# A change to a kernel

A Trainium2 kernel in raw Bass. Each change is traced through the code before it is run; then its result is given, and at the end why.

## The inputs

From the reference program:

~~~python
D_MODEL = 1024
BATCH = 1
SEQ = 1024
DEPTH = 1
D_MIX = D_MODEL
D_SGU = D_MIX // 2
SGU_GROUPS = 4
SGU_GROUP_DIM = D_SGU // SGU_GROUPS
CHUNK = 128
N_HEADS = 8
HEAD_DIM = (D_MIX - D_SGU) // N_HEADS
N_KV_HEADS = 2
GQA_GROUP = N_HEADS // N_KV_HEADS
ROT_DIM = HEAD_DIM // 4
ROPE_THETA = 500000.0
IDX_HEADS = 8
IDX_DIM = 64
TOPK_MAX = 256
Q_BLOCK = 128
D_FF = 4 * D_MODEL
EPS = 1e-6
COL_SIZES = (D_SGU, D_SGU,
             N_HEADS * HEAD_DIM,
             N_KV_HEADS * HEAD_DIM,
             N_KV_HEADS * HEAD_DIM,
             IDX_HEADS * IDX_DIM,
             IDX_DIM,
             IDX_HEADS)
D_IN = sum(COL_SIZES)
_first_inputs = first_inputs
_narrow_inputs = first_inputs
RWKV_WIDTH = D_MODEL // 2
RWKV_HEAD = 64
RWKV_HEADS = RWKV_WIDTH // RWKV_HEAD
DECAY_LORA = 64
AAA_LORA = 64
GATE_LORA = 128
LNX_EPS = 64e-5
DECAY_SCALE = math.exp(-0.5)
SSM_WIDTH = D_MODEL // 2
SSM_GROUP = 16
SSM_GROUPS = SSM_WIDTH // SSM_GROUP
SSM_STATE = 64
def setup_inputs(seed=0):
    out = dict(first_inputs(seed))
    for name, value in second_inputs(seed + 1).items():
        if name != "x":
            out[name + "_2"] = value
    return out
def setup_inputs(seed=0):
    import zlib
    import numpy as np
    out = dict(_drawn_inputs(seed))
    spreads = {}
    factors = {}
    for name, (base, spread) in spreads.items():
        noise = np.random.default_rng([zlib.crc32(name.encode()), seed]).standard_normal(out[name].shape)
        drawn = base * np.exp(spread * noise) if base else spread * noise
        out[name] = __import__('jax').numpy.asarray(drawn.astype(out[name].dtype))
    for name, factor in factors.items():
        out[name] = (out[name] * factor).astype(out[name].dtype)
    return out
~~~

## The kernel

This version passes the check below. Parts that the changes do not touch are left out, as marked.

~~~python
from contextlib import ExitStack
import numpy as np
import concourse.bass as bass
from concourse import mybir
P = 128
S = 1024
D = 1024
HALF = 512
KT = D // P
NT = S // P
D_SGU = 512
HEADS = 8
HD = 64
# ... lines 14 to 59 left out
class Signal:
    def __init__(self, nc, ctx, name):
        self.sem = nc.alloc_semaphore(name) if ctx is None else ctx.enter_context(nc.semaphore(name))
        self.n = 0
    def at(self, count):
        return self.n + count
class Share:
    def __init__(self, of, base, every=1):
        self.sem, self.of, self.base, self.every = of.sem, of, base, every
    def at(self, count):
        return self.of.n + self.base + self.every * count
class Core:
    def __init__(self, nc, ctx, dram):
        self.nc, self.ctx, self.dram = nc, ctx, dram
# ... lines 74 to 81 left out
        self.setup = self.flag("setup_loaded")
        self.slab_loaded = [self.flag(f"slab_loaded_{i}") for i in range(RING)]
        self.slab_used = self.flag("slab_used")
        self.slab_high = self.flag("slab_high")
        self.slab_split = self.flag("slab_split")
        self.tile_high = self.flag("tile_high")
        self.tile_split = self.flag("tile_split")
        self.part_free = self.flag("part_free")
        self.acc_free = self.flag("acc_free")
        self.posted = self.flag("posted")
        self.sq_ready = self.flag("square_ready")
        self.odd_ready = self.flag("odd_square_ready")
        self.pair_summed = self.flag("square_pair_summed")
        self.sq_used = self.flag("square_used")
        self.root_ready = self.flag("root_ready")
        self.scale_ready = self.flag("scale_ready")
        self.scaled = self.flag("scaled")
        self.act_done = self.flag("act_done")
        self.dve_done = self.flag("dve_done")
        self.pool_done = self.flag("pool_done")
        self.pe_done = self.flag("pe_done")
        self.load_done = self.flag("load_done")
        self.store_done = self.flag("store_done")
    def sbuf(self, ctx, name, shape, dt=F32):
        n = self.names[name] = self.names.get(name, 0) + 1
        return ctx.enter_context(self.nc.sbuf_tensor(name if n == 1 else f"{name}_{n}", shape, dt))
# ... lines 108 to 120 left out
    def flag(self, name):
        if self.passing is None:
            return Signal(self.nc, self.ctx, name)
        self.passing.append(Signal(self.nc, None, name))
        return self.passing[-1]
# ... lines 126 to 135 left out
class Chain:
    def __init__(self, eng, of):
        self.eng, self.of, self.n = eng, of, of.n
    def step(self, ins):
        ins.then_inc(self.of.sem, 1)
        self.n += 1
        return self.n
    def wait(self, n=None):
        self.eng.wait_ge(self.of.sem, self.n if n is None else n)
    def __call__(self, ins):
        self.step(ins)
# ... lines 147 to 161 left out
    K.setup.n = 32
def split(dve, chain, x, high, low):
    sem, value = chain
# ... lines 165 to 184 left out
def dense(nc, K, weights, n_tiles, kg, kt, rhs, width, step, on="scalar", post=None, parts=None, to_split=None,
# ... lines 186 to 189 left out
    spans = [(lo, min(HALF, width - lo)) for lo in range(0, width, HALF)]
# ... lines 191 to 196 left out
    ahead, after = K.turn_of_ring()
# ... lines 198 to 207 left out
    with ExitStack() as ctx:
# ... lines 209 to 266 left out
        def drain(eng):
            def tile(i, j):
# ... lines 269 to 274 left out
                step(eng, acc(j), i * un + j, j % 2).then_inc(K.acc_free.sem, 1)
# ... lines 276 to 325 left out
def rms_norm(nc, K, ctx, src, tiles, out, gain, bias=None, add=None, size=None, eps="eps",
             side=None, store=None):
# ... lines 328 to 433 left out
def opening(nc, K, x, of, cos, sin, room, w_val):
    LATER = 2 * KT
    psum = K.psum
    with ExitStack() as ctx:
# ... lines 438 to 447 left out
        _, after = K.turn_of_ring()
        at = {}
        with nc.Block() as block:
# ... lines 451 to 490 left out
            def _(dve):
                c = Chain(dve, K.dve_done)
                def scale(t):
                    dve.wait_ge(K.root_ready.sem, root0 + 2)
                    c.step(dve.tensor_tensor(out=x[:, t, :], in0=x[:, t, :], in1=root, op=ALU.mult))
# ... lines 496 to 503 left out
                for k in range(KT):
# ... lines 505 to 508 left out
                    else:
                        dve.wait_ge(K.slab_used.sem, used0 + RING + k)
                        ins = dve.scalar_tensor_tensor(out=part, in0=w, scalar=silu_c[:, k:k + 1], in1=part,
# ... lines 512 to 516 left out
                c.step(dve.tensor_tensor(out=K.mod[:, 0:KT], in0=psum[:, 6, 0:KT], in1=K.col("b_ada", 0, KT), op=ALU.add))
# ... lines 518 to 522 left out
                for t in (0, 2, 4, 6, 7):
                    c.step(dve.tensor_scalar(x[:, t, :], x[:, t, :], K.mod[:, 8 + t:9 + t], K.mod[:, t:t + 1],
# ... lines 525 to 558 left out
def rotated_product(nc, K, x, parts, rot, cos, sin, room, val, w_idx, w_val):
# ... lines 560 to 564 left out
    ahead, after = K.turn_of_ring()
    assert ahead
    with ExitStack() as ctx:
# ... lines 568 to 576 left out
        swapped, times_sin, times_cos, rotated = (
            K.flag(n).sem for n in ("rot_swapped", "rot_times_sin", "rot_times_cos", "rotated"))
# ... lines 579 to 582 left out
        with nc.Block() as block:
# ... lines 584 to 646 left out
            def _(dve):
# ... lines 648 to 669 left out
                def add_mod(q):
# ... lines 671 to 675 left out
                    else:
                        dve.wait_ge(mod_added.sem, mod_added.n + q)
                        ins = dve.scalar_tensor_tensor(out=to, in0=slots[q % 4], scalar=weight, in1=to, op0=ALU.mult,
# ... lines 679 to 704 left out
def score_at(b):
    return P * (b * (b + 1) // 2)
SCORED = [7, 6, 5, 4, 3, 2]
SIGNED = 2
HALF_ULP = 2.0 ** -24 * (1 + 2.0 ** -20)
def index_scores(nc, K, rot, w_idx, score, bits):
    QI, KI, BANKS, RELUS = 5, 9, 4, 3
    steps = [(b, h) for b in SCORED for h in range(HEADS)]
    with ExitStack() as ctx:
        relu = K.sbuf(ctx, "relu_scores", [P, RELUS, S])
        scores_ready, relu_done, score_added, causal_done = (
            K.flag(n).sem for n in ("scores_ready", "relu_done", "score_added", "causal_done"))
        psum = K.psum
        def keys(bank, n):
            if n <= HALF:
                return psum[:, bank, 0:n]
            return psum[:, bank:bank + 2, :].rearrange("p b f -> p (b f)")[:, 0:n]
        with nc.Block() as block:
            @block.tensor
            def _(pe):
                for i, (b, h) in enumerate(steps):
                    if i >= BANKS:
                        pe.wait_ge(relu_done, i - BANKS + 1)
                    rows, n = slice((h % 2) * HD, (h % 2 + 1) * HD), (b + 1) * P
                    for lo in range(0, n, HALF):
                        w = min(HALF, n - lo)
                        mm = pe.matmul(psum[:, 2 * (i % BANKS) + lo // HALF, 0:w],
                                       rot[rows, QI + h // 2, b * P:(b + 1) * P], rot[rows, KI, lo:lo + w],
                                       start=True, stop=True)
                    mm.then_inc(scores_ready, 1)
            @block.scalar
            def _(act):
                for i, (b, h) in enumerate(steps):
                    act.wait_ge(scores_ready, i + 1)
                    if i >= RELUS:
                        act.wait_ge(score_added, i - RELUS + 1)
                    n = (b + 1) * P
                    act.activation(relu[:, i % RELUS, 0:n], keys(2 * (i % BANKS), n), ACT.Relu, scale=HD ** -0.5) \
                        .then_inc(relu_done, 1)
            @block.vector
            def _(dve):
                for i, (b, h) in enumerate(steps):
                    n = (b + 1) * P
                    s, w = score[:, score_at(b):score_at(b) + n], w_idx[:, b, h:h + 1]
                    dve.wait_ge(relu_done, i + 1)
                    if h == 0:
                        ins = dve.tensor_scalar(s, relu[:, i % RELUS, 0:n], w, None, op0=ALU.mult)
                    else:
                        dve.wait_ge(score_added, i)
                        ins = dve.scalar_tensor_tensor(out=s, in0=relu[:, i % RELUS, 0:n], scalar=w, in1=s,
                                                       op0=ALU.mult, op1=ALU.add)
                    ins.then_inc(score_added, 1)
            @block.gpsimd
            def _(pool):
                for bit in range(31):
                    pool.memset(bits[:, 0, bit:bit + 1], (2 << bit) - 1)
                    pool.memset(bits[:, 1, bit:bit + 1], 1 << bit)
                pool.memset(score[:, 0:score_at(2)], 0.0).then_inc(causal_done, 1)
                pool.wait_ge(causal_done, 1)
                for b in (0, 1):
                    own = score[:, score_at(b) + b * P:score_at(b + 1)]
                    pool.affine_select(out=own, in_=own, pattern=[[-1, P]], compare_op=ALU.is_ge, fill=NEVER,
                                       base=0, channel_multiplier=1).then_inc(causal_done, 1)
                for a, b in enumerate(SCORED):
                    pool.wait_ge(score_added, HEADS * (a + 1))
                    own = score[:, score_at(b) + b * P:score_at(b + 1)]
                    pool.affine_select(out=own, in_=own, pattern=[[-1, P]], compare_op=ALU.is_ge, fill=FAR,
                                       base=0, channel_multiplier=1).then_inc(causal_done, 1)
# ... lines 773 to 778 stand in the diff
    assert ahead
    with ExitStack() as ctx:
        def ints(name, shape):
            return K.sbuf(ctx, name, shape, I32)
        w_high = K.sbuf(ctx, "weight_high", [P, 2, KT * P], F32R)
        w_low = K.sbuf(ctx, "weight_low", [P, 2, KT * P], F32R)
        above = K.sbuf(ctx, "above", [P, 2, S], mybir.dt.uint8)
        signs = K.sbuf(ctx, "signs", [P, SIGNED, S], mybir.dt.bfloat16)
        count = K.sbuf(ctx, "count", [P, TILES])
        below = K.sbuf(ctx, "below_zero", [P, TILES])
        most, side, grow = (K.sbuf(ctx, n, [P, SIGNED]) for n in ("most_less", "side", "to_next"))
        take, sign, test, top = (ints(n, [P, TILES]) for n in ("bit_taken", "sign_bits", "test_bits", "top_bit"))
        step = ints("step_bits", [P, 31, TILES])
# ... lines 792 to 806 stand in the diff
            def _(sp):
                sp.dma_start(w[:], K.dram["w_spatial"]).then_inc(K.load_done.sem, 16)
                sp.dma_start(bias[:], K.dram["b_spatial"].broadcast_to([P, 4, P])).then_inc(K.load_done.sem, 16)
                for s in range(RING, slabs):
                    sp.wait_ge(K.slab_used.sem, used0 + s + 1)
                    sp.dma_start(K.ring[:, s % RING, :], K.dram["w_u"][s - RING]) \
                        .then_inc(K.slab_loaded[s % RING].sem, 16)
                prefetch(sp, K, after, used0, slabs)
            @block.tensor
            def _(pe):
                for s in range(RING):
                    pe.wait_ge(slab_split, s + 1)
                    for kk in range(PER):
                        k, cols = s * PER + kk, slice(kk * D_SGU, (kk + 1) * D_SGU)
                        for n in range(NT):
                            at = slice(n * P, (n + 1) * P)
                            for m, (x, v) in enumerate(((high, w_high), (high, w_low), (low, w_high))):
                                mm = pe.matmul(K.psum[:, n, :], x[:, k, at], v[:, s % 2, cols],
                                               start=(k == 0 and m == 0), stop=(k == KT - 1 and m == 2))
                    mm.then_inc(K.slab_used.sem, 1)
                def sum_mod():
                    pe.wait_ge(token_gelued, NT)
                    for n in range(4):
                        for t in range(KT):
                            mm = pe.matmul(K.psum[:, 7, n * KT + t:n * KT + t + 1], zu[:, n, t * P:(t + 1) * P],
                                           K.const("ones")[:, 0:1], start=True, stop=True)
                    mm.then_inc(K.pe_done.sem, 1)
                for t in range(4):
                    s = RING + t
                    if t == 1:
                        sum_mod()
                    pe.wait_ge(slab_split, s + 1)
                    pe.wait_ge(token_gelued, 2 * t + 2)
                    if t == 3:
                        pe.wait_ge(mod_made.sem, mod_made.n + 1)
                    for k in range(KT):
                        at = slice(k * P, (k + 1) * P)
                        for m, (v, x) in enumerate(((w_high, high), (w_high, low), (w_low, high))):
                            for h in range(2):
                                mm = pe.matmul(K.psum[:, 2 * t + h, :], v[:, s % 2, at],
                                               x[:, k, h * HALF:(h + 1) * HALF],
                                               start=(k == 0 and m == 0), stop=(k == KT - 1 and m == 2))
                    mm.then_inc(K.slab_used.sem, 1)
                pe.wait_ge(mask_made, 1)
                pe.wait_ge(normed, NT)
                for m in range(8):
                    g, h = m // 2, m % 2
                    pe.wait_ge(gate_gelued, m // 2 + 1)
                    for q in range(4):
                        mm = pe.matmul(K.psum[:, m, q * P:(q + 1) * P], zv[:, h * 4 + q, g * P:(g + 1) * P], w[:, g, :],
                                       start=True, stop=True)
                    mm.then_inc(mix_ready, 1)
            @block.scalar
            def _(act):
                def split_high(s):
                    slot = s % RING
                    if s >= 2:
                        act.wait_ge(K.slab_used.sem, used0 + RING + s - 1)
                    act.wait_ge(K.slab_loaded[slot].sem, loaded0[slot] + 16 * (s // RING + 1))
                    act.activation(w_high[:, s % 2, :], K.ring[:, slot, :], ACT.Copy).then_inc(slab_high, 1)
                def gelu_gate(t):
                    act.wait_ge(K.slab_used.sem, used0 + RING + RING + t + 1)
                    act.wait_ge(K.pe_done.sem, pe0 + 1)
                    act.activation(zu[:, t, :], K.psum[:, 2 * t:2 * t + 2, :].rearrange("p b f -> p (b f)"),
                                   ACT.Gelu_apprx_tanh).then_inc(gate_gelued, 1)
                def square(n):
                    act.wait_ge(token_gelued, n + 1)
                    if n:
                        act.wait_ge(squared, n)
                    for g in range(4):
                        ins = act.activation(scrap[:, g * P:(g + 1) * P], zv[:, n, g * P:(g + 1) * P], ACT.Square,
                                             accum_out=ms[:, n, g:g + 1])
                    ins.then_inc(squared, 1)
                def gelu(n):
                    act.activation(zv[:, n, :], K.psum[:, n, :], ACT.Gelu_apprx_tanh).then_inc(token_gelued, 1)
                def scale(n):
                    for g in range(4):
                        z = zv[:, n, g * P:(g + 1) * P]
                        ins = act.activation(z, z, ACT.Copy, scale=ms[:, n, g:g + 1])
                    ins.then_inc(normed, 1)
                def count_signs(i):
                    act.wait_ge(test_made, i + 1)
                    for j in range(SIGNED):
                        b = SCORED[j]
                        if i:
                            act.wait_ge(signs_counted, SIGNED * (i - 1) + j + 1)
                        act.activation(signs[:, j, 0:(b + 1) * P], score[:, score_at(b):score_at(b + 1)], ACT.Sign,
                                       scale=side[:, j:j + 1], bias=test[:, j:j + 1].bitcast(F32),
                                       accum_out=count[:, j:j + 1]).then_inc(signs_counted, 1)
                split_high(0)
                split_high(1)
                for i in range(31):
                    count_signs(i)
                    if i == 1:
                        split_high(2)
                    if i == 4:
                        split_high(3)
                    if i == 6:
                        split_high(4)
                    if i == 8:
                        act.wait_ge(K.slab_used.sem, used0 + RING + RING)
                        for n in range(4):
                            gelu(n)
                    if i == 9:
                        for n in range(4, NT):
                            gelu(n)
                    if i == 10:
                        split_high(5)
                    if 10 <= i < 18:
                        square(i - 10)
                    if i in (14, 17):
                        gelu_gate((i - 14) // 3)
                    if i in (15, 18):
                        split_high(6 + (i - 15) // 3)
                    if i == 18:
                        act.wait_ge(squared, NT)
                        act.activation(ms[:], ms[:], ACT.Sqrt, scale=1.0 / P, bias=K.col("eps")).then_inc(root_made, 1)
                    if 20 <= i < 24:
                        if i == 20:
                            act.wait_ge(inverted, 1)
                        scale(2 * (i - 20))
                        scale(2 * (i - 20) + 1)
                    if i in (24, 25):
# ... lines 930 to 939 stand in the diff
                                       in1=zu[:, g, h * HALF:(h + 1) * HALF], op=ALU.mult).then_inc(K.pool_done.sem, 1)
            @block.vector
            def _(dve):
                c = Chain(dve, K.dve_done)
                def split_low(s):
                    dve.wait_ge(slab_high, high0 + s + 1)
                    dve.tensor_tensor(out=w_low[:, s % 2, :], in0=K.ring[:, s % RING, :],
                                      in1=w_high[:, s % 2, :].bitcast(F32), op=ALU.subtract).then_inc(slab_split, 1)
                def add_bias(m):
                    g = m // 2
                    dve.wait_ge(mix_ready, m + 1)
                    if m >= 4:
                        dve.wait_ge(K.pool_done.sem, pool0 + m - 3)
                    dve.scalar_tensor_tensor(
                        out=mixed[:, m % 4, :].rearrange("p (n t) -> p n t", n=4),
                        in0=K.psum[:, m, :].rearrange("p (n t) -> p n t", n=4), scalar=K.col("g_sgu_v", g),
                        in1=bias[:, g:g + 1, :].broadcast_to([P, 4, P]), op0=ALU.mult, op1=ALU.add) \
                        .then_inc(mix_biased, 1)
                counted = [0, 0]
                def keys(j):
                    b = SCORED[j]
                    return score[:, score_at(b):score_at(b + 1)]
                def count_above(j, limit, op=ALU.is_ge):
                    if counted[j % 2]:
                        c.wait(counted[j % 2])
                    counted[j % 2] = c.step(dve.tensor_scalar(
# ... lines 966 to 976 stand in the diff
                                                           in1=found[:, cols], op0=ALU.logical_shift_left,
                                                           op1=ALU.bitwise_or))
                def next_test(cols, bit, added):
                    c.wait(added)
                    return c.step(dve.tensor_tensor(out=test[:, cols], in0=found[:, cols], in1=step[:, bit, cols],
                                                    op=ALU.bitwise_or))
                def add_mod_bias():
                    dve.wait_ge(K.pe_done.sem, pe0 + 1)
                    c(dve.tensor_tensor(out=K.mod[:, 16:48], in0=K.psum[:, 7, 0:32], in1=K.col("b_ada", 16, 32),
                                        op=ALU.add))
                    dve.scalar_tensor_tensor(out=K.mod[:, 32:40], in0=K.mod[:, 32:40], scalar=1.0,
                                             in1=K.col("g_pre_ffn", 0, 8), op0=ALU.add, op1=ALU.mult)
                    for first, gain in ((16, "g_post_mix"), (40, "g_post_ffn")):
                        ins = dve.tensor_tensor(out=K.mod[:, first:first + 8], in0=K.mod[:, first:first + 8],
                                                in1=K.col(gain, 0, 8), op=ALU.mult)
                    ins.then_inc(mod_made.sem, 1)
                split_low(0)
                split_low(1)
                for j in range(TILES):
                    count_above(j, 0.0)
                c.wait()
                c(dve.tensor_scalar(below[:], count[:], TOPK - 0.5, None, op0=ALU.is_lt))
                c(dve.tensor_copy(take[:], below[:]))
                c(dve.tensor_scalar(sign[:], take[:], 31, 31, op0=ALU.logical_shift_left, op1=ALU.arith_shift_right))
                c.step(dve.tensor_scalar(side[:], below[:, theirs], 2.0, -1.0, op0=ALU.mult, op1=ALU.add))
                for j in range(SIGNED):
                    limit = (SCORED[j] + 1) * P - 2 * TOPK + 1.0
                    c.step(dve.tensor_scalar(most[:, j:j + 1], below[:, j:j + 1], -2.0 * limit - 0.5, limit, op0=ALU.mult,
                                             op1=ALU.add))
                c(dve.tensor_scalar(top[:], sign[:], -(1 << 31), None, op0=ALU.bitwise_and))
                c.step(dve.tensor_copy(found[:, ours], top[:, ours]))
                c.step(dve.memset(found[:, theirs], 0))
                wide = [P, 31, TILES]
                c(dve.tensor_tensor(out=step[:], in0=bits[:, 0, :].unsqueeze(2).broadcast_to(wide),
# ... lines 1011 to 1022 stand in the diff
                        add_mod_bias()
                    if i == 20:
                        dve.wait_ge(root_made, 1)
                        dve.reciprocal(ms[:], ms[:]).then_inc(inverted, 1)
# ... lines 1027 to 1033 stand in the diff
                    theirs_taken = c.step(dve.tensor_tensor(out=take[:, theirs], in0=count[:, theirs], in1=most[:],
                                                            op=ALU.is_le))
                    added = add_bit(ours, bit, taken)
                    theirs_added = add_bit(theirs, bit, theirs_taken)
                    if bit:
                        tested = next_test(ours, bit - 1, added)
                        next_test(theirs, bit - 1, theirs_added)
                        c.wait()
                        dve.sem_inc(test_made, 1)
                c.wait()
                add_bias(6)
                add_bias(7)
                c(dve.tensor_tensor(out=found[:, theirs], in0=found[:, theirs], in1=top[:, theirs], op=ALU.bitwise_or))
                for j in range(SIGNED):
                    count_above(j, found[:, j:j + 1].bitcast(F32), ALU.is_gt)
                c(dve.scalar_tensor_tensor(out=grow[:], in0=found[:, theirs].bitcast(F32), scalar=-HALF_ULP, in1=side[:],
                                           op0=ALU.mult, op1=ALU.mult))
                c(dve.scalar_tensor_tensor(out=grow[:], in0=count[:, theirs], scalar=TOPK - 0.5, in1=grow[:],
                                           op0=ALU.is_ge, op1=ALU.mult))
                c(dve.tensor_tensor(out=found[:, theirs].bitcast(F32), in0=found[:, theirs].bitcast(F32), in1=grow[:],
                                    op=ALU.add))
                K.dve_done.n = c.n
    K.slab_high.n += slabs
    K.load_done.n += 32
    K.pool_done.n += 8
    K.pe_done.n += 1
    mod_made.n += 1
    K.slab_used.n += slabs
    for f in K.slab_loaded:
        f.n += 32
def attend(nc, K, rot, val, never, found, out, gated):
    Q, KK = 0, 4
    LOGITS, TURNED, VALUES = 0, 4, 6
    COPIES, SUMS = 4, 4
    order = SCORED + [1, 0]
    steps = [(b, u) for b in order for u in range(HEADS)]
    pairs = len(steps) // 2
    banks = [(i, half) for i, (b, _) in enumerate(steps) for half in range(1 if b < 4 else 2)]
    bank_of = {step: n for n, step in enumerate(banks)}
    last_bank = [max(n for n, (of, _) in enumerate(banks) if of == i) for i in range(len(steps))]
    with ExitStack() as ctx:
        logit = rot[:, 5:5 + COPIES, :]
        above = K.sbuf(ctx, "above", [P, S], mybir.dt.uint8)
        equal, rank = K.sbuf(ctx, "equal", [P, S]), K.sbuf(ctx, "rank", [P, S])
        count, need = K.sbuf(ctx, "count", [P, 1]), K.sbuf(ctx, "ties_needed", [P, 1])
        turned = K.sbuf(ctx, "p_turned_sbuf", [P, 2, NT, 2, 4, P])
        low = K.sbuf(ctx, "minus_max", [P, 2, HEADS])
        total = K.sbuf(ctx, "exp_sum", [P, SUMS, HEADS])
        y_t = K.sbuf(ctx, "y_by_feature", [P, 2, HALF])
        y = K.sbuf(ctx, "y_by_token", [P, 2, HEADS, HD])
        scrap = K.sbuf(ctx, "square_out", [P, HEADS * HD])
        ms = K.sbuf(ctx, "mean_square", [P, 2])
        power = K.sbuf(ctx, "power", [P, 1])
        (logits_ready, logits_masked, exp_done, p_turned, p_copied_even, p_copied_odd, pv_ready, y_evicted, y_by_token,
         sum_inverted, y_made, y_squared, mean_made, inverted, y_scaled, y_turned, y_stored, power_set) = (K.flag(n).sem for n in (
             "logits_ready", "logits_masked", "exp_done", "p_turned", "p_copied_even", "p_copied_odd", "pv_ready",
             "y_evicted", "y_by_token", "sum_inverted", "y_made", "y_squared", "y_mean_made", "y_inverted", "y_scaled",
             "y_turned", "y_stored", "power_set"))
        psum = K.psum
        p_copied = (p_copied_even, p_copied_odd)
        gated_squares = turned[:, 1].rearrange("p k g j t -> p (k g j t)").rearrange("p (t s) -> p t s", s=S)
        gated_root = rot[:, 9, :]
        gated_squared, gated_summed, gated_rooted, gated_normed = K.sq_ready, K.sq_used, K.root_ready, K.scaled
# ... lines 1097 to 1102 left out
        def turned_bank(n):
            i, half = banks[n]
            b, u = steps[i]
            k, width = 4 * half, min(4, b + 1 - 4 * half)
            return (turned[:, (i // HEADS) % 2, k:k + width, u % 2, u // 2, :],
                    psum[:, TURNED + n % 2, 0:width * P].rearrange("p (k t) -> p k t", t=P))
# ... lines 1109 to 1117 left out
        with nc.Block() as block:
# ... lines 1119 to 1207 left out
            def _(act):
                def exponentials(i):
# ... lines 1210 to 1214 left out
                    act.activation(logit[:, i % COPIES, 0:n], logit[:, i % COPIES, 0:n], ACT.Exp, scale=-1.0,
                                   bias=low[:, a % 2, u:u + 1], accum_out=total[:, a % SUMS, u:u + 1]) \
# ... lines 1217 to 1220 left out
                def mean_square(a):
# ... lines 1222 to 1224 left out
                    act.activation(scrap[:], y[:, a % 2].rearrange("p h d -> p (h d)"), ACT.Square,
                                   accum_out=ms[:, a % 2:a % 2 + 1]).then_inc(y_squared, 1)
# ... lines 1227 to 1229 left out
                act.activation(gated_root, psum[:, VALUES:VALUES + 2, :].rearrange("p b f -> p (b f)"), ACT.Ln,
                               scale=1.0 / D_SGU, bias=K.col("eps")).then_inc(gated_rooted.sem, 1)
# ... lines 1232 to 1245 left out
            def _(dve):
                c = Chain(dve, K.dve_done)
                selected = []
                def select(j, part):
                    s, n = never[:, score_at(SCORED[j]):score_at(SCORED[j] + 1)], (SCORED[j] + 1) * P
                    found_j, same, at = found[:, j:j + 1].bitcast(F32), equal[:, 0:n], rank[:, 0:n]
                    if part == 0:
                        c(dve.tensor_scalar(above[:, 0:n], s, found_j, None, op0=ALU.is_gt, op1=ALU.add,
                                            accum_out=count[:]))
                    if part == 1:
                        c(dve.tensor_scalar(same, s, found_j, None, op0=ALU.is_equal))
                    if part == 2:
                        c(dve.tensor_scalar(need[:], count[:], -1.0, float(TOPK), op0=ALU.mult, op1=ALU.add))
# ... lines 1259 to 1268 left out
                def mask(i):
                    b, u = steps[i]
                    a, n = i // HEADS, (b + 1) * P
                    if u == 0 and a < len(SCORED):
# ... lines 1273 to 1276 left out
                    dve.tensor_tensor_reduce(out=logit[:, i % COPIES, 0:n], in0=keys(LOGITS + 2 * (i % 2), n),
                                             in1=never[:, score_at(b):score_at(b + 1)], scale=-HD ** -0.5,
                                             scalar=3.0e38, op0=ALU.add, op1=ALU.min,
                                             accum_out=low[:, a % 2, u:u + 1]).then_inc(logits_masked, 1)
# ... lines 1281 to 1312 left out
                for i in range(len(steps) + 18):
                    if i < len(steps):
                        mask(i)
                    if i // HEADS + 1 < len(SCORED):
# ... lines 1317 to 1334 left out
def mix_and_ffn(nc, K, x_twin, room_twin, hid_twin, weights, x_from, w_up, w_down, gain, bias, first, x_dram, kept, out=None):
# ... lines 1336 to 1338 left out
    ahead, after = K.turn_of_ring()
# ... lines 1340 to 1380 left out
    with ExitStack() as ctx:
# ... lines 1382 to 1450 left out
        def wait(eng, of, count):
            eng.wait_ge(of.sem, of.at(count))
# ... lines 1453 to 1471 left out
        def wait_taken(eng, j):
            who, count = takers[j]
            wait(eng, {"PE": sq_summed, "DVE": acc_added, "POOL": pool_added}[who], count)
# ... lines 1475 to 1490 left out
        with nc.Block() as block:
# ... lines 1492 to 1650 left out
            def _(pe):
# ... lines 1652 to 1676 left out
                def sum_acc(bank, of, count):
                    wait(pe, acc_added, count)
# ... lines 1679 to 1799 left out
            def _(act):
# ... lines 1801 to 1839 left out
                def square_x(group, h, t, count, first_tile=0):
                    act.wait_ge(added.sem, added0 + count)
# ... lines 1842 to 1873 left out
                def round_term(of, count):
                    if count:
                        wait(act, t_made, count)
# ... lines 1877 to 1913 left out
                def square_hidden(at, count, signal):
                    wait(act, relu_done, count)
# ... lines 1916 to 2016 left out
                for i in range(PAIRS):
                    if i:
                        count = relu_21(i - 1)
                        if i + 1 < PAIRS:
                            wait(act, relu_done, count)
                            seed(i + 1)
                        square_hidden(tiles(records[(i - 1) % 2], 6), count, h21_made)
# ... lines 2024 to 2130 left out
            def _(dve):
# ... lines 2132 to 2142 left out
                def wait_root(count):
                    wait(dve, root_made, count)
# ... lines 2145 to 2148 left out
                def step(ins):
                    made[0] += 1
                    ins.then_inc(tmp_made.sem, 1)
                def add_scaled(h, t, of, column, count, tmp, root_o, op=ALU.add):
                    wait_read()
                    step(dve.scalar_tensor_tensor(out=tmp, in0=of, scalar=K.mod[:, column + t:column + t + 1],
# ... lines 2155 to 2158 left out
                    last_read[:] = [added, added0 - added.n + count + 1]
# ... lines 2160 to 2201 left out
                def rest_of_first_h(k):
# ... lines 2203 to 2205 left out
                    if bias is None:
                        ins = dve.tensor_tensor(out=low, in0=of, in1=high, op=ALU.subtract)
                    else:
                        ins = dve.scalar_tensor_tensor(out=low, in0=of, scalar=bias(k), in1=high, op0=ALU.add, op1=ALU.subtract)
# ... lines 2210 to 2214 left out
                def make_term(of, a, b, sign=None):
                    if sign is None:
                        ins = dve.tensor_tensor(out=wide(of[2]), in0=a, in1=b, op=ALU.subtract)
                    else:
                        ins = dve.scalar_tensor_tensor(out=wide(of[2]), in0=a, scalar=-1.0, in1=b, op0=ALU.mult, op1=ALU.subtract)
                    ins.then_inc(t_made.sem, 1)
                def rest_of_term(of, count):
                    wait(dve, t_rounded, count)
# ... lines 2223 to 2287 left out
                def add_early(h, t, of, count, op=ALU.add):
                    wait(dve, y_kept, count)
# ... lines 2290 to 2298 left out
                def add_second(h, t, count):
                    add_scaled(h, t, output_of(h, t), 40, count, tmp_down, root_o_down, ALU.add if t < OUTS else ALU.subtract)
# ... lines 2301 to 2525 left out
def shift_and_features(nc, K, normed, h, parts, parts_dram, decay_dram, gate_dram, mag, s5_dram):
# ... lines 2527 to 2536 left out
    ahead, after = K.turn_of_ring()
# ... lines 2538 to 2556 left out
    with ExitStack() as ctx:
# ... lines 2558 to 2625 left out
        with nc.Block() as block:
            @block.vector
            def _(dve):
                c = Chain(dve, K.dve_done)
                def done(event, ins):
                    assert c.step(ins) == dve_at[event]
# ... lines 2632 to 2657 left out
                    done(("before", j, g), dve.tensor_tensor(out=tmp[:, g, :], in0=run[:, g, :], in1=rate[:, g, :],
                                                             op=ALU.subtract))
# ... lines 2660 to 2767 left out
                def inputs_to_state(o):
# ... lines 2769 to 2773 left out
                    c.step(dve.tensor_tensor(out=win[:, o], in0=spread(x, B), in1=powers(0, B), op=ALU.mult))
# ... lines 2775 to 2777 left out
                def state_to_outputs(o):
# ... lines 2779 to 2781 left out
                    c.step(dve.tensor_tensor(out=q[:, o], in0=spread(x, PW), in1=powers(0, PW), op=ALU.mult))
# ... lines 2783 to 2966 left out
            def _(pe):
# ... lines 2968 to 2983 left out
                def gate_lora(j, g):
# ... lines 2985 to 2987 left out
                    c.step(pe.matmul(psum[:, bank, :], up[:, 1, j * P:(j + 1) * P], zm[:, 4, at(g)], start=True, stop=True))
                def rates(j, g):
# ... lines 2990 to 2993 left out
                    c.step(pe.matmul(psum[:, 5, :], up[64:128, 0, cols], zm[64:128, 0, at(g)], start=True, stop=True))
                def sums(j, g):
# ... lines 2996 to 2998 left out
                    c.step(pe.matmul(psum[:, 6 + g, :], K.const("head_ones"), norm[:, g, :], start=True, stop=True))
                def bonus_sums(j, g):
                    pe.wait_ge(dve_sem, dve_at["rk", j, g])
                    c.step(pe.matmul(psum[:, 6 + g, :], K.const("head_ones"), e0[:, g, :], start=True, stop=True))
# ... lines 3003 to 3047 left out
            def _(act):
                c = Chain(act, K.act_done)
                def done(event, ins):
                    assert c.step(ins) == act_at[event]
# ... lines 3052 to 3086 left out
                    act.wait_ge(dve_sem, dve_at["before", j, g])
# ... lines 3088 to 3167 left out
def rwkv_chunks(nc, K, parts_dram, con, decay, y, bonus, gate, room, more_room, u_tokens, u_dram):
    H, LEVELS = HEADS, 4
    with ExitStack() as ctx:
        def buf(name, shape):
            return K.sbuf(ctx, name, list(shape))
        def signals(*names):
            return [K.flag(n).sem for n in names]
# ... lines 3175 to 3230 left out
        with nc.Block() as block:
# ... lines 3232 to 3568 left out
            def _(dve):
# ... lines 3570 to 3579 left out
                def mask_low(n):
                    dve.wait_ge(low_ready, n + 1)
                    for odd in range(2):
                        ins = dve.tensor_tensor(
# ... lines 3584 to 3619 left out
                def make_rho(n):
                    dve.wait_ge(rho_ready, n + 1)
                    for c in range(2):
                        ins = dve.tensor_tensor(out=rho[:, c], in0=bank_heads(4 + c)[:, 0:WT, :],
                                                in1=parts[:, n % 2, RHO, :, c * CH:(c + 1) * CH], op=ALU.add)
                    ins.then_inc(rho_made, 1)
                def make_y(n):
                    dve.wait_ge(inside_copied, 2 * n + 2)
                    dve.wait_ge(y_ready, n + 1)
                    for c in range(2):
                        at = y[:, :, n * P + c * CH:n * P + (c + 1) * CH]
                        ins = dve.tensor_tensor(out=at, in0=bank_heads(5)[:, c * WT:(c + 1) * WT, :], in1=at, op=ALU.add)
# ... lines 3632 to 3636 left out
                def norm(n):
# ... lines 3638 to 3642 left out
                    for j in range(WT):
                        ins = dve.scalar_tensor_tensor(out=at[:, j, :], in0=at[:, j, :], scalar=K.col("lnx_w", j),
# ... lines 3645 to 3693 left out
            def _(pool):
# ... lines 3695 to 3709 left out
                def decays(n):
                    if n:
                        pool.wait_ge(m_made, n)
                    for c in range(2):
                        ins = pool.tensor_tensor(
# ... lines 3715 to 3740 left out
    ahead, after = K.turn_of_ring()
# ... lines 3742 to 3815 left out
    ahead, after = K.turn_of_ring()
# ... lines 3817 to 3902 left out
def ssm_blocks(nc, K, s5, u, y):
# ... lines 3904 to 3906 left out
    with ExitStack() as ctx:
# ... lines 3908 to 3913 left out
        (u_turned, u_copied, v_ready, out_ready, out_copied, y_turned, y_made) = (K.flag(n).sem for n in (
# ... lines 3915 to 3919 left out
        with nc.Block() as block:
            @block.vector
            def _(dve):
                c = Chain(dve, K.dve_done)
                for b in range(2):
                    ready = c.step(dve.memset(x[:, b, :, :, 0:1], 0.0))
                for four in range(QUADS):
# ... lines 3927 to 3930 left out
                    for m, (v, e) in enumerate(((v_re, er), (v_im, ei), (v_im, er), (v_re, ei))):
                        if four:
                            c.wait(at["states", four - 1])
                        c.step(dve.tensor_tensor(out=t[:, m], in0=v, in1=e, op=ALU.mult))
                    at["turned", four] = c.n
                    c.wait(c.n - 2)
                    c.step(dve.tensor_tensor(out=t[:, 0], in0=t[:, 0], in1=t[:, 1], op=ALU.add))
                    c.wait(c.n - 1)
                    c.step(dve.tensor_tensor(out=t[:, 2], in0=t[:, 2], in1=t[:, 3], op=ALU.subtract))
                    for o in range(2):
                        c.wait(at["turned", four] + 1 + o)
                        for i in range(4):
                            s = 4 * four + i
                            c.step(dve.tensor_tensor_scan(run[:, o, i, :], mag[:, s:s + 1].broadcast_to([P, P]),
# ... lines 3945 to 3950 left out
                    for m, (r, e) in enumerate(((r_re, e_re), (r_im, e_im), (r_re, e_im), (r_im, e_re))):
                        c.step(dve.tensor_tensor(out=t[:, m, :, 1:P], in0=r, in1=e, op=ALU.mult))
                    for o, op in ((0, ALU.subtract), (1, ALU.add)):
                        c.wait(c.n - 2 + o)
                        c.step(dve.tensor_tensor(out=x[:, four % 2, o, :, 1:P], in0=t[:, 2 * o, :, 1:P],
# ... lines 3956 to 4048 left out
def combine(nc, K, ya, yb, ys, gate, gate_dram):
    dram = K.dram
    with ExitStack() as ctx:
        stage = K.sbuf(ctx, "sigmoid", [P, 2, 2, HALF])
        gated, mixed = K.flag("glu_gated"), K.flag("glu_mixed")
# ... lines 4054 to 4056 left out
        def mix(dve, t, j):
# ... lines 4058 to 4062 left out
            dve.tensor_tensor(out=tile, in0=tile, in1=stage[:, j], op=ALU.mult).then_inc(mixed.sem, 1)
            dve.wait_ge(mixed.sem, t + 1)
# ... lines 4065 to 4071 left out
def build(nc, dram):
    with ExitStack() as ctx:
        K = Core(nc, ctx, dram)
        full, narrow = KT * P, WT * P
        K.ring_order = [
            (dram["w_ada"], full), (dram["w_rot"], full), (dram["w_v"], full),
            (dram["w_out"], full), ([dram["w_shift"][t] for t in SHIFT_ORDER], full), (dram["w_u2"], full),
            (dram["w_rwkv_proj"], narrow), (dram["w_glu"][0:KT], narrow), (dram["w_glu"][KT:2 * KT], narrow),
            (dram["w_out2"], full),
        ]
        load_setup(nc, K)
        K.passing = []
        x_t = dram["x"].rearrange("(t p) s -> p t s", p=P)
        merged, merged_operand = K.twin(ctx, "merged", [P, KT, S])
        with ExitStack() as proj:
# ... lines 4087 to 4089 left out
            score = K.sbuf(proj, "score", [P, score_at(NT)])
            bits = K.sbuf(proj, "bit_table", [P, 2, 31], I32)
            found = K.sbuf(proj, "found_bits", [P, len(SCORED)], I32)
            zu = merged[:, 0:4, :]
            zv = merged[:, 4:8, :].rearrange("p t (a f) -> p (t a) f", f=D_SGU)
            with ExitStack() as inner:
                parts = K.pair(inner, "h", [P, KT, S])
                with ExitStack() as angles:
# ... lines 4098 to 4101 left out
                    rotated_product(nc, K, merged, parts, rot, cos, sin, score, val, w_idx, w_val)
                index_scores(nc, K, rot, w_idx, score, bits)
                select_and_gate(nc, K, parts, zu, zv, score, bits, rot, found)
            attend(nc, K, rot, val, score, found, merged[:, 4:8, :], merged[:, 0:4, :])
# ... lines 4106 to 4186 left out
def lay_out(x):
    w_in, q0 = x["w_in"][0], 2 * D_SGU
# ... lines 4189 to 4210 left out
    out = {
        "cols": cols, "consts": shape_constants(), "x": np.ascontiguousarray(x["x"][0].T),
        "positions": x["positions"], "w_ada": x["w_ada"][0].reshape(KT, P, 6, D).transpose(2, 0, 1, 3).reshape(6 * KT, P, D), "w_u": slabs(w_in[:, 0:512], KT),
        "w_rot": slabs(w_rot, KT), "w_v": k_slabs(w_in[:, 512:1024], D_SGU),
# ... lines 4215 to 4271 left out
~~~

## The check

Each version is built for the chip and then run in the instruction-level simulator with its race detector on. The run must end, and the outputs must be finite and agree with the reference within bounds. A version can fail by a data race, a semaphore race, a deadlock, NaN or inf, wrong values, a read of memory that it has not written, or a refusal by the build. The simulator fills memory that was never written with NaN and refuses most reads of bytes that still belong to an earlier tile.

## Change 1, to the kernel above

~~~diff
--- before.py
+++ after.py
@@ -773,6 +773,8 @@
 def select_and_gate(nc, K, parts, zu, zv, score, bits, rot, found):
     high, low = parts
     PER, TILES = 2, len(SCORED)
+    NARROW, FOLDS = TILES - 1, 4
+    LEFT = (SCORED[NARROW] + 1) * P >> (FOLDS - 1)
     ours, theirs = slice(SIGNED, TILES), slice(0, SIGNED)
     slabs = 2 * RING
     ahead, after = K.turn_of_ring()
@@ -792,15 +794,16 @@
         w = K.sbuf(ctx, "w_spatial", [P, 4, P])
         bias = K.sbuf(ctx, "b_spatial", [P, 4, P])
         ms = K.sbuf(ctx, "mean_squares", [P, NT, 4])
-        scrap = K.sbuf(ctx, "square_out", [P, D_SGU])
+        marks = K.sbuf(ctx, "marks", [P, (SCORED[NARROW] + 1) * P])[:]
         mixed = rot[:, 7:9, :].rearrange("p o (b f) -> p (o b) f", b=2)
+        scrap = mixed[:, 0, :]
         used0, loaded0, load0 = K.slab_used.n, [f.n for f in K.slab_loaded], K.load_done.n
         pool0, pe0 = K.pool_done.n, K.pe_done.n
         mod_made = K.shared_flag("mod_added")
         (slab_split, token_gelued, gate_gelued, squared, root_made, inverted, normed, mask_made, mix_ready,
-         mix_biased, test_made, signs_counted) = (K.flag(n).sem for n in (
+         mix_biased, test_made, signs_counted, narrow_folded) = (K.flag(n).sem for n in (
              "gate_slab_split", "token_gelued", "gate_gelued", "gate_squared", "gate_root",
-             "gate_inverted", "gate_normed", "gate_mask_made", "mix_ready", "mix_biased", "test_made", "signs_counted"))
+             "gate_inverted", "gate_normed", "gate_mask_made", "mix_ready", "mix_biased", "test_made", "signs_counted", "narrow_folded"))
         slab_high, high0 = K.slab_high.sem, K.slab_high.n
         with nc.Block() as block:
             @block.sync
@@ -930,10 +933,24 @@
                         gelu_gate(i - 22)
             @block.gpsimd
             def _(pool):
+                def fold_narrow(i):
+                    b = SCORED[NARROW]
+                    pool.wait_ge(test_made, i + 1)
+                    pool.tensor_scalar(marks, score[:, score_at(b):score_at(b + 1)], test[:, NARROW:NARROW + 1].bitcast(F32),
+                                       None, op0=ALU.is_ge).then_inc(narrow_folded, 1)
+                    for n in range(1, FOLDS):
+                        width = (b + 1) * P >> n
+                        pool.wait_ge(narrow_folded, FOLDS * i + n)
+                        pool.tensor_tensor(out=marks[:, 0:width], in0=marks[:, 0:width], in1=marks[:, width:2 * width],
+                                           op=ALU.add).then_inc(narrow_folded, 1)
                 pool.wait_ge(K.load_done.sem, load0 + 32)
                 pool.tensor_tensor(out=w[:], in0=w[:], in1=K.const("t_ge_s").unsqueeze(1).broadcast_to([P, 4, P]),
                                    op=ALU.mult).then_inc(mask_made, 1)
+                for i in range(30):
+                    fold_narrow(i)
                 for m in range(8):
+                    if m == 2:
+                        fold_narrow(30)
                     g, h = m // 2, m % 2
                     pool.wait_ge(mix_biased, m + 1)
                     pool.tensor_tensor(out=zu[:, g, h * HALF:(h + 1) * HALF], in0=mixed[:, m % 4, :],
@@ -966,11 +983,17 @@
                         above[:, j % 2, 0:(SCORED[j] + 1) * P], keys(j), limit, None, op0=op, op1=ALU.add,
                         accum_out=count[:, j:j + 1]))
                     return counted[j % 2]
-                def count_tests(done):
+                def count_tests(i, done):
                     c.wait(done)
-                    for j in range(SIGNED, TILES):
-                        done = count_above(j, test[:, j:j + 1].bitcast(F32))
-                    return done
+                    for j in range(SIGNED, NARROW):
+                        count_above(j, test[:, j:j + 1].bitcast(F32))
+                def count_folded(i):
+                    dve.wait_ge(narrow_folded, FOLDS * (i + 1))
+                    c.wait(counted[NARROW % 2])
+                    counted[NARROW % 2] = c.step(dve.tensor_scalar(
+                        above[:, NARROW % 2, 0:LEFT], marks[:, 0:LEFT], 1.0, None, op0=ALU.mult, op1=ALU.add,
+                        accum_out=count[:, NARROW:NARROW + 1]))
+                    return counted[NARROW % 2]
                 def add_bit(cols, bit, taken):
                     c.wait(taken)
                     return c.step(dve.scalar_tensor_tensor(out=found[:, cols], in0=take[:, cols], scalar=bit,
@@ -1011,12 +1034,12 @@
                                     in1=sign[:].unsqueeze(1).broadcast_to(wide), op=ALU.bitwise_and))
                 c(dve.tensor_tensor(out=step[:], in0=step[:], in1=bits[:, 1, :].unsqueeze(2).broadcast_to(wide),
                                     op=ALU.bitwise_xor))
-                c.wait(next_test(theirs, 30, c.n))
+                tested = next_test(ours, 30, c.n)
+                c.wait(next_test(theirs, 30, tested))
                 dve.sem_inc(test_made, 1)
-                tested = next_test(ours, 30, c.n)
                 for i in range(31):
                     bit = 30 - i
-                    all_counted = count_tests(tested)
+                    count_tests(i, tested)
                     if i in (2, 5, 7, 11, 16, 19):
                         split_low(2 + (2, 5, 7, 11, 16, 19).index(i))
                     if i == 18:
@@ -1027,7 +1050,7 @@
                     if i in (28, 29, 30):
                         add_bias(2 * (i - 28))
                         add_bias(2 * (i - 28) + 1)
-                    c.wait(all_counted)
+                    c.wait(count_folded(i))
                     taken = c.step(dve.scalar_tensor_tensor(out=take[:, ours], in0=count[:, ours], scalar=TOPK - 0.5,
                                                             in1=below[:, ours], op0=ALU.is_ge, op1=ALU.not_equal))
                     dve.wait_ge(signs_counted, SIGNED * (i + 1))
~~~

### Trace

1. Hunks in order.
 - Constants: `NARROW = TILES - 1` = 5, `FOLDS` = 4, `LEFT` = 384 >> 3 = 48.
 - Buffers: `scrap` (512 columns) goes. `marks` (384 columns) arrives, and `scrap` becomes `mixed[:, 0, :]`, inside `rot[:, 7:9, :]`. A flag `narrow_folded` is added.
 - Pool: `fold_narrow(i)` is added, folds 0..29 before the gating loop and fold 30 at `m == 2`.
 - DVE: `count_tests` stops at j = 4, and `count_folded(i)` counts tile 5 from `marks`.
 - DVE start: the `ours` test for bit 30 moves before the first `test_made` increment.
 - DVE loop: `c.wait(all_counted)` becomes `c.wait(count_folded(i))`.

2. Fold arithmetic. `SCORED[5]` is 2, so `score[:, score_at(2):score_at(3)]` is columns 384 to 768, 384 wide, the width of `marks`. The compare writes 384 zeros or ones. n=1 gives width 192, with in1 at 192:384. n=2 gives 96, with in1 at 96:192. n=3 gives 48, with in1 at 48:96. The remainder is 48 columns, each at most 8, equal to `LEFT`. Their sum is the full count, at most 384. The uint8 output in `above[:, 1, 0:48]` holds values up to 8, and the count goes to fp32 `count[:, 5:6]`. The values agree with the former direct count.

3. Do the fold steps wait on each other? The compare increments `narrow_folded` to 4i+1, and n=1 waits for 4i+1. It then makes 4i+2, which n=2 awaits, and n=3 awaits 4i+3 and makes 4i+4. For i=0 the waits are 1, 2, 3 and DVE waits 4. For i=15 they are 61, 62, 63 and DVE waits 64. For i=30 they are 121, 122, 123 and DVE waits 124. Each add has out equal to in0 exactly and in1 disjoint, so no partial overlap occurs within an instruction. Every core works on its own partitions, and the semaphore waits cover the chain.

4. Can fold i+1 overwrite `marks` while DVE still reads it? Fold i+1 opens with `pool.wait_ge(test_made, i + 2)`. DVE raises `test_made` to i+2 only at the end of trip i, after `c.wait()` on every chain step, and the `count_folded(i)` read is one of them. The order is closed for i = 0 to 29, and trip 30 has no successor.

5. Does Pool read `test[:, 5:6]` while DVE rewrites it? `next_test(ours, bit - 1, added)` comes after `c.wait(count_folded(i))`, and that step itself waited for narrow_folded 4(i+1), hence for the compare that read `test`. In the other direction, the first increment formerly preceded the write of `ours`. The diff now makes `tested = next_test(ours, 30, c.n)` first, then `c.wait(next_test(theirs, 30, tested))`, then `sem_inc`. Both halves are complete before Pool or ACT starts. In later trips the plain `c.wait()` precedes the increment. Clean.

6. Is the DVE chain still whole? In `count_tests`, j=2 uses slot 0, j=3 slot 1, j=4 slot 0, each waiting on the former user of its `above` slot. `count_folded` waits for `counted[1]`, the j=3 step, and then writes slot 1. The returned number is later than the steps for j=2, 3 and 4, so `c.wait(count_folded(i))` covers all four counts before `take[:, ours]` reads them. The one chained step of `add_mod_bias` at i=18 sits lower in the same chain. After the loop, `count_above(1, ...)` waits on `counted[1]`, the folded step of trip 30.

7. Deadlock by the inserted folds: `test_made` reaches 1 before the loop and i+2 after trip i. Pool's fold 29 needs 30, made at the end of trip 28. Trip 28 runs `add_bias(0)` and `add_bias(1)`, with no Pool wait since m < 4, then `count_folded(28)`, satisfied by fold 28, before the gating loop. Trip 29 runs `add_bias(2)` and `add_bias(3)`, also without a Pool wait, and awaits fold 29. Trip 30 runs `add_bias(4)`, waiting for `pool0 + 1`, and `add_bias(5)`, waiting for `pool0 + 2`. Pool after fold 29 does m=0 and m=1, whose mix_biased 1 and 2 came in trip 28. Both waits end.

8. The tail: at m=2 Pool enters fold 30, needing test_made 31, made at the end of trip 29. `count_folded(30)` therefore returns. `add_bias(6)` then needs `pool0 + 3`, that is m=2, whose mix_biased 3 came in trip 29. `add_bias(7)` needs m=3 likewise. No cycle through PE appears either: `mask_made` is issued before fold 0, and ACT's gate work depends on `test_made`, PE, the slab loads, DVE's `inverted` (which waits for ACT's `root_made` of trip 18) and its own earlier trips. The placement at `m == 2` is exactly what trip 30 needs.

9. Does the aliased `scrap` collide? ACT writes `mixed[:, 0, :]` in `square(0..7)` during trips 10 to 17. `mixed[:, 0]` is next written by `add_bias(0)`, which waits for `mix_ready` 1. PE issues that after `normed` reaches 8, and ACT makes `normed` from trip 20 on, after `act.wait_ge(squared, NT)`. So the squares have finished. Earlier readers of `rot` 7 and 8 are the index matmuls. ACT's squares follow `token_gelued`, hence `slab_used` from PE matmuls of this block, which follow those reads in PE order. The Trainium skill's TensorE page gives matmuls program-order completion. No other instruction in the printed block reads `rot` there.

10. Consecutive squares: `square(n)` still waits for `squared` n, and the four pieces of one n write disjoint columns. The scratch contents are never read, since only `ms` is used.

11. Legality and space. Pool operands `marks`, `score`, `test` are all SBUF, so the ban on PSUM does not bite. The scalar is a [P,1] column of an int32 tile seen as fp32. Compare and add are elementwise. `marks` takes 1536 bytes per partition against 2048 for the old scratch, so space shrinks. `score` for tile 2 was written and masked in `index_scores`, and `marks` is fully written by the compare before any read.

12. Weighing: the riskiest access is fold i+1 writing `marks` against DVE's read in trip i, closed by the `c.wait()` before `dve.sem_inc(test_made, 1)`. The next is the Pool order around `m == 2`, which step 7 and step 8 run to the end. What remains is only whether the builder accepts a Pool compare with a pointer scalar, against which nothing printed speaks. The forecast is a pass.

Verdict before the run: it passes the check (chance of passing: 88 in 100).

### Result

The version passed the check. It also gave the right result on a Trainium2 chip.

## Why change 1 passed

A near version failed with a data race:

~~~text
RaceCondition: Single-core race (core 0)
READ(test_bits) without proper synchronization with prior op WRITE(test_bits) which is DVE instruction #216, but this READ is only synchronized with DVE instructions through #215.
Prior Instruction I-2937 : DVE TensorTensor wait:S[dve_done]>=59 out=[dt.int32@test_bits_set+2:[[6, 128], [1, 4]]] in=[dt.int32@found_bits_set+2:[[6, 128], [1, 4]], dt.int32@step_bits_set+182:[[186, 128], [1, 4]]] op=AluOpType.bitwise_or  update:S[dve_done]++1
[cut]
~~~

From that version to this one:

~~~diff
--- before.py
+++ after.py
@@ -944,10 +944,12 @@
                         pool.tensor_tensor(out=marks[:, 0:width], in0=marks[:, 0:width], in1=marks[:, width:2 * width],
                                            op=ALU.add).then_inc(narrow_folded, 1)
-                for i in range(31):
-                    fold_narrow(i)
                 pool.wait_ge(K.load_done.sem, load0 + 32)
                 pool.tensor_tensor(out=w[:], in0=w[:], in1=K.const("t_ge_s").unsqueeze(1).broadcast_to([P, 4, P]),
                                    op=ALU.mult).then_inc(mask_made, 1)
+                for i in range(30):
+                    fold_narrow(i)
                 for m in range(8):
+                    if m == 2:
+                        fold_narrow(30)
                     g, h = m // 2, m % 2
                     pool.wait_ge(mix_biased, m + 1)
@@ -1033,7 +1035,7 @@
                 c(dve.tensor_tensor(out=step[:], in0=step[:], in1=bits[:, 1, :].unsqueeze(2).broadcast_to(wide),
                                     op=ALU.bitwise_xor))
-                c.wait(next_test(theirs, 30, c.n))
+                tested = next_test(ours, 30, c.n)
+                c.wait(next_test(theirs, 30, tested))
                 dve.sem_inc(test_made, 1)
-                tested = next_test(ours, 30, c.n)
                 for i in range(31):
                     bit = 30 - i
~~~

The change gives Pool a read of `test[:, NARROW:NARROW + 1]`, column 5, gated only by `pool.wait_ge(test_made, i + 1)`. That column lies in `ours` (columns 2 to 5), so the first increment of `test_made` must follow the `ours` write. Two lines ensure it: `tested = next_test(ours, 30, c.n)`, then `c.wait(next_test(theirs, 30, tested))`, before `dve.sem_inc(test_made, 1)`. In later trips a plain `c.wait()` precedes the increment.

The near version waited only for the `theirs` test, incremented, and wrote `ours` afterwards. Its message fits: the prior write is a DVE `bitwise_or` on four columns from `test_bits_set+2`, reading `step_bits_set+182`, which is 30 × 6 + 2, so bit 30 of `ours`. The read was ordered only through #215 and the write is #216. The message does not name the reader; it is likely Pool's first `fold_narrow` compare. ACT reads only columns 0 and 1, and DVE waits on its own chain. Before this change no other engine read `ours`, so the late write was harmless.

Rule, from message and code: a separate `sem_inc` covers only writes that its engine has already waited for or put an explicit drain behind. Reuse of `marks` is closed by the trip's `c.wait()`, which includes DVE's folded read.

The trace in hindsight. The forecast was right. Step 5 decided it: it found the reordered `ours` test before the first increment, the point that the near version's message reports as missing. By the printed waits the near version also placed `mask_made` behind all 31 folds, which would deadlock at fold 29 against `add_bias(0)` of trip 28; steps 7 and 8 cover that order, and the message does not report it.

Step 8 is false in "exactly what trip 30 needs": fold 30 needs `test_made` 31, from the end of trip 29, and `add_bias(6)` comes only after `count_folded(30)`, so by the printed waits any place from m = 0 to m = 6 would serve (not run).

Step 9 is false in "No other instruction in the printed block reads `rot` there": Pool reads `mixed[:, 0, :]` at m = 0 and m = 4, ordered by `mix_biased`.

The result settles step 12's doubt about the Pool compare with a pointer scalar: it was built and ran, on a chip too.

To carry over. When a second engine starts to read part of a buffer behind an existing semaphore that a separate `sem_inc` raises, check that the very first increment follows a completed wait or an explicit drain behind that part's write, not only behind the write of the part the earlier reader used.
